# A change to a kernel

A Trainium2 kernel in Tile for eight cores. Each change is traced through the code before it is run; then its result is given, and at the end why.

## The inputs

From the reference program:

~~~python
D_MODEL = 2048
BATCH = 1
SEQ = 256
DEPTH = 1
S5_WIDTH = D_MODEL // 2
S5_GROUP = 16
S5_GROUPS = S5_WIDTH // S5_GROUP
S5_STATE = 64
LRU_WIDTH = D_MODEL // 2
LRU_BLOCKS = 16
LRU_BLOCK = LRU_WIDTH // LRU_BLOCKS
CONV_WIDTH = 4
LRU_C = 8.0
HEAD_DIM = 128
N_HEADS = 8
ATTN_WIDTH = N_HEADS * HEAD_DIM
Q_BLOCK = 128
N_BRANCH = 3
D_FF = 4 * D_MODEL
IN_COLS = S5_WIDTH + LRU_WIDTH + 3 * ATTN_WIDTH + N_BRANCH * D_MODEL
EPS = 1e-6
kernel_name = "hybrid_s5_rglru_stickbreak_gated"
~~~

The reference program's inputs, by name, type and shape, before any split over the cores:

~~~text
x: bfloat16 [1, 256, 2048]
norm_mix_g: bfloat16 [1, 2048]
w_in: bfloat16 [1, 2048, 11264]
b_gate: bfloat16 [1, 6144]
s5_lam_re: bfloat16 [1, 64, 64]
s5_lam_im: bfloat16 [1, 64, 64]
s5_log_dt: bfloat16 [1, 64]
s5_b_re: bfloat16 [1, 64, 64, 16]
s5_b_im: bfloat16 [1, 64, 64, 16]
s5_c_re: bfloat16 [1, 64, 16, 64]
s5_c_im: bfloat16 [1, 64, 16, 64]
s5_d: bfloat16 [1, 1024]
s5_w_glu: bfloat16 [1, 1024, 1024]
s5_b_glu: bfloat16 [1, 1024]
lru_conv_w: bfloat16 [1, 4, 1024]
lru_conv_b: bfloat16 [1, 1024]
lru_w_r: bfloat16 [1, 16, 64, 64]
lru_b_r: bfloat16 [1, 16, 64]
lru_w_i: bfloat16 [1, 16, 64, 64]
lru_b_i: bfloat16 [1, 16, 64]
lru_lambda: bfloat16 [1, 1024]
w_br_s5: bfloat16 [1, 1024, 2048]
w_br_lru: bfloat16 [1, 1024, 2048]
w_br_attn: bfloat16 [1, 1024, 2048]
w_out: bfloat16 [1, 2048, 2048]
norm_mlp_g: bfloat16 [1, 2048]
w_up: bfloat16 [1, 2048, 8192]
w_down: bfloat16 [1, 8192, 2048]
final_norm_g: bfloat16 [2048]
~~~

## The kernel

This version passes the check below. Parts that the changes do not touch are left out, as marked.

~~~python
import contextlib
import itertools
import math
from concourse import mybir, bass
bf = mybir.dt.bfloat16
f32 = mybir.dt.float32
i32 = mybir.dt.int32
AX = ("core_a", "core_b", "hbm")
OP = mybir.AluOpType
AF = mybir.ActivationFunctionType
MAGIC = 12582912.0
TWO_PI = 2.0 * math.pi
def input_shard_spec():
    return {
        "s5_lam_re": (None, AX, None), "s5_lam_im": (None, AX, None), "s5_log_dt": (None, AX),
        "s5_b_re": (None, AX, None, None), "s5_b_im": (None, AX, None, None),
        "s5_c_re": (None, AX, None, None), "s5_c_im": (None, AX, None, None),
        "s5_d": (None, AX), "s5_w_glu": (None, None, AX), "s5_b_glu": (None, AX),
        "lru_conv_w": (None, None, AX), "lru_conv_b": (None, AX),
        "lru_w_r": (None, AX, None, None), "lru_b_r": (None, AX, None),
        "lru_w_i": (None, AX, None, None), "lru_b_i": (None, AX, None), "lru_lambda": (None, AX),
        "w_br_s5": (None, None, AX), "w_br_lru": (None, None, AX), "w_br_attn": (None, None, AX),
# ... lines 23 to 25 left out
def kernel(tc, ins, outs):
    nc = tc.nc
    out = outs[0]
    with contextlib.ExitStack() as st:
# ... lines 30 to 37 left out
        def G(shape, dt, name):
            return pool.tile(shape, dt, name=name)
        def P(shape, dt, name, bufs=1):
            return prep.tile(shape, dt, name=name, bufs=bufs)
        def T(shape, dt, name, bufs=1):
            return (late or early).tile(shape, dt, name=name, bufs=bufs)
        BANKS = {"a": 3, "b": 2, "c": 3}
        ring = itertools.cycle("acacacbb")
        def ps(shape, dt=f32, tag=None):
            tag = tag or next(ring)
            return pp.tile(shape, dt, name="ps" + tag, tag="ps" + tag, bufs=BANKS[tag])
        def W(shape, name, offset):
            return wpool.tile(shape, bf, name=name, offset=offset)
        st.enter_context(tc.manual_schedule(engines={mybir.EngineType.PE, mybir.EngineType.Pool, mybir.EngineType.SP}))
        ge_all = G([128, 8, 256], bf, "ge_all")
        y_all = [G([128, 8, 256], bf, f"y_all{b}") for b in range(3)]
        m_all = [G([128, 8, 2, 128], bf, f"m_all{h}") for h in range(2)]
        hg_all = [G([128, 8, 2, 128], bf, f"hg_all{h}") for h in range(2)]
        shared = [ge_all, *y_all, *m_all, *hg_all]
        V = nc.vector
        ident = G([128, 128], bf, "ident")
        nc.gpsimd.memset(ident[:], 1.0)
        nc.gpsimd.affine_select(out=ident[:], in_=ident[:], pattern=[[-1, 128]], compare_op=OP.is_equal, fill=0.0, base=0, channel_multiplier=1)
        ti = T([128, 64], i32, "ti")
        nc.gpsimd.iota(ti[:], pattern=[[1, 64]], base=0, channel_multiplier=0)
        tf = T([128, 64], f32, "tf")
        nc.vector.tensor_copy(out=tf[:], in_=ti[:])
        mC = T([128, 2], f32, "mC")
        mi = T([128, 2], i32, "mi")
        nc.gpsimd.iota(mi[:], pattern=[[16, 2]], base=0, channel_multiplier=1)
        V.tensor_scalar(out=mi[:], in0=mi[:], scalar1=16, scalar2=None, op0=OP.bitwise_and)
        V.tensor_scalar(out=mC[:], in0=mi[:], scalar1=0, scalar2=None, op0=OP.is_equal)
        mB = T([128, 2], f32, "mB")
        nc.gpsimd.memset(mB[:], 1.0)
        nc.gpsimd.affine_select(out=mB[:], in_=mB[:], pattern=[[-64, 2]], compare_op=OP.is_ge, fill=0.0, base=0, channel_multiplier=1)
        nc.gpsimd.affine_select(out=mB[:], in_=mB[:], pattern=[[64, 2]], compare_op=OP.is_ge, fill=0.0, base=63, channel_multiplier=-1)
        m4 = T([128, 4], f32, "m4")
        nc.gpsimd.memset(m4[:], 1.0)
# ... lines 76 to 85 left out
        SYNC = mybir.DependencyInfo(mybir.DependencyClass.Sync, mybir.DependencyReason.DATA)
        hist = []
        def load(dst, src, us, paced=True, hold=None):
            d = nc.sync.dma_start(out=dst, in_=src)
            if hold is not None:
                tc.add_manual_dep(d.ins, hold.ins.name, SYNC, reason="after the exchange is sent")
            if paced:
                acc = 0.0
                for i in range(len(hist) - 1, -1, -1):
                    if acc >= 2.4:
                        tc.add_manual_dep(d.ins, hist[i][0].ins.name, SYNC, reason="bounded DMA queue")
                        break
                    acc += hist[i][1]
            hist.append((d, us))
        x2 = ins["x"][0].rearrange("(h p) n -> p h n", p=128)
        xt = P([128, 2, 2048], bf, "xt")
# ... lines 102 to 106 left out
        wn = [W([128, 16, 128], f"wn{i}", 4096 * i) for i in range(5)]
        wg = [W([128, 16, 256], f"wg{i}", 20480 + 8192 * i) for i in range(3)]
        def load_n(i, parts=1, paced=True):
            n = 16 // parts
            for q in range(parts):
                load(wn[i][:, n * q:n * q + n], w_in[:, n * q:n * q + n, bass.ds(pid * 128 + 1024 * i, 128)], 2.92 / parts, paced)
        load_n(0, 2, False)
        RA = T([25, 128], bf, "RA")
        RB = T([17, 128], bf, "RB")
# ... lines 116 to 133 left out
        for i in (2, 1, 0):
            if i == 1:
                load(wglu[:], ins["s5_w_glu"][0].rearrange("(j p) n -> p j n", p=128), 1.46)
            for q in range(2):
                load(wg[i][:, 8 * q:8 * q + 8], w_in[:, 8 * q:8 * q + 8, bass.ds(pid * 256 + 5120 + 2048 * i, 256)], 1.6)
        wbr = [G([128, 8, 256], bf, f"wbr{i}") for i in range(3)]
        for i, n in ((2, "w_br_attn"), (1, "w_br_lru"), (0, "w_br_s5")):
            load(wbr[i][:], ins[n][0].rearrange("(j p) n -> p j n", p=128), 1.6)
        xo = G([128, 2, 256], bf, "xo")
        load(xo[:], x2[:, :, bass.ds(pid * 256, 256)], 0.4)
        wout = G([128, 16, 256], bf, "wout")
        wo = ins["w_out"][0].rearrange("(j p) n -> p j n", p=128)
        for q in range(2):
            load(wout[:, 8 * q:8 * q + 8], wo[:, 8 * q:8 * q + 8], 1.6)
        wup = G([128, 16, 1024], bf, "wup")
        wu = ins["w_up"][0].rearrange("(j p) n -> p j n", p=128)
        def load_up(q, hold=None, parts=(0, 1)):
            for k in parts:
                load(wup[:, 8 * k:8 * k + 8, 256 * q:256 * q + 256], wu[:, 8 * k:8 * k + 8, 256 * q:256 * q + 256], 1.6, hold=hold if k == parts[0] else None)
        wdn = [W([128, 2, 8, 256], f"wdn{q}", (0, 8192, 20480, 28672)[q]) for q in range(4)]
        wd = ins["w_down"][0].rearrange("(r m p) n -> p r m n", p=128, m=8)
        def load_dn(q):
            for k in range(2):
                load(wdn[q][:, k], wd[:, :, 2 * q + k], 1.6)
        warm = ps([128, 128], tag="c")
        for _ in range(70):
            nc.tensor.matmul(warm[:], lhsT=ident[:], rhs=ident[:], start=True, stop=True)
        NOSYNC = mybir.DependencyInfo(mybir.DependencyClass.NoSync, mybir.DependencyReason.DATA)
        def after(inst, *prev):
            for p in prev:
                tc.add_manual_dep(inst.ins, p.ins.name, NOSYNC, reason="issue order")
            return inst
        R3 = T([4, 2, 64], bf, "R3")
        nc.vector.tensor_copy(out=R3[:], in_=ldt[:].unsqueeze(2).to_broadcast([4, 2, 64]))
        pT = ps([128, 29], bf, tag="b")
        nc.tensor.transpose(out=pT[:, 4:29], in_=RA[:], identity=ident[0:25, 0:25])
        nc.tensor.transpose(out=pT[:, 0:4], in_=R3[:].rearrange("a b c -> a (b c)"), identity=ident[0:4, 0:4])
        pc = G([128, 29], f32, "pc")
        V.tensor_copy(out=pc[:], in_=pT[:])
        g1 = lambda j: pc[:, 4 + j:5 + j]
        ss = T([128, 2, 2], f32, "ss")
        junk = P([128, 1024], bf, "junk")
        junk2 = P([128, 1024], bf, "junk2")
        sq_i = None
        for h in range(2):
            sq_i = nc.scalar.activation(out=junk[:], in_=xt[:, h, 1024:2048], func=AF.Square, scale=2048 ** -0.5, accum_out=ss[:, h, 0:1])
            V.scalar_tensor_tensor(out=junk2[:], in0=xt[:, h, 0:1024], scalar=1.0 / 2048, in1=xt[:, h, 0:1024], op0=OP.mult, op1=OP.mult, accum_out=ss[:, h, 1:2])
        ms = T([128, 2], f32, "ms")
        rstd1 = T([128, 2], f32, "rstd1")
        diag = T([128, 2, 128], bf, "diag")
        xT = G([128, 16, 256], bf, "xT")
        for h in range(2):
            V.tensor_scalar(out=ms[:, h:h + 1], in0=ss[:, h, 0:1], scalar1=ss[:, h, 1:2], scalar2=1e-6, op0=OP.add, op1=OP.add)
            pw_i = nc.gpsimd.tensor_tensor(out=rstd1[:, h:h + 1], in0=ms[:, h:h + 1], in1=neghalf[:, 0:1], op=OP.pow)
            V.tensor_scalar(out=diag[:, h], in0=ident[:], scalar1=rstd1[:, h:h + 1], scalar2=None, op0=OP.mult)
        def late_dma(out, in_):
            after(nc.gpsimd.dma_start(out=out, in_=in_), pw_i)
        late_dma(out=RB[9:10, :], in_=ins["s5_d"][:])
        late_dma(out=RB[10:14, :], in_=ins["lru_conv_w"][0])
# ... lines 193 to 202 left out
        S = lambda i: sp[:, i, :]
        dt_, zr, fr = S(0), S(1), S(2)
        after(nc.scalar.activation(out=dt_, in_=ldtc, func=AF.Exp), tbl0)
        V.tensor_tensor(out=zr, in0=lre, in1=dt_, op=OP.mult)
        pw = T([128, 3, 5, 4], f32, "pw")
        jb = tf[:, 0:5].unsqueeze(2).to_broadcast([128, 5, 4])
        V.tensor_tensor(out=pw[:, 2], in0=jb, in1=zr.unsqueeze(1).to_broadcast([128, 5, 4]), op=OP.mult)
# ... lines 210 to 213 left out
        V.scalar_tensor_tensor(out=la[:, 0:1], in0=lam, scalar=-1.0, in1=lam, op0=OP.mult, op1=OP.max)
        after(nc.scalar.activation(out=la[:, 1:2], in_=la[:, 0:1], func=AF.Exp, scale=-1.0), tbl0)
        ln_i = nc.scalar.activation(out=la[:, 2:3], in_=la[:, 1:2], func=AF.Ln, bias=1.0)
        tbl1 = after(nc.scalar.preload_act_table_set("silu_and_others"), rj_i, ln_i, sq_i)
        V.scalar_tensor_tensor(out=S(3), in0=lim, scalar=1.0 / TWO_PI, in1=dt_, op0=OP.mult, op1=OP.mult)
        V.tensor_scalar(out=S(4), in0=S(3), scalar1=MAGIC, scalar2=MAGIC, op0=OP.add, op1=OP.subtract)
        V.tensor_tensor(out=fr, in0=S(3), in1=S(4), op=OP.subtract)
        V.tensor_tensor(out=pw[:, 0], in0=jb, in1=fr.unsqueeze(1).to_broadcast([128, 5, 4]), op=OP.mult)
        V.tensor_scalar(out=pw[:, 1], in0=pw[:, 0], scalar1=0.25, scalar2=None, op0=OP.add)
        rnd0 = T([128, 2, 5, 4], f32, "rnd0")
        V.tensor_scalar(out=rnd0[:], in0=pw[:, 0:2], scalar1=MAGIC, scalar2=MAGIC, op0=OP.add, op1=OP.subtract)
        V.tensor_tensor(out=rnd0[:], in0=pw[:, 0:2], in1=rnd0[:], op=OP.subtract)
        KS = TWO_PI * (1 - 1e-7)
        tr = T([128, 2, 5, 4], f32, "tr")
        i1 = after(nc.scalar.activation(out=S(5), in_=fr, func=AF.Sin, scale=math.pi), tbl1)
        i2 = after(nc.scalar.activation(out=S(6), in_=zr, func=AF.Tanh, scale=0.5), tbl1)
        i3 = after(nc.scalar.activation(out=tr[:], in_=rnd0[:], func=AF.Sin, scale=KS), tbl1)
        lp = T([128, 2, 5, 4], f32, "lp")
        V.tensor_tensor(out=lp[:], in0=rj[:].unsqueeze(1).to_broadcast([128, 2, 5, 4]), in1=tr[:], op=OP.mult)
        lpr, lpi = lp[:, 1], lp[:, 0]
        V.tensor_tensor(out=S(13), in0=lre, in1=lre, op=OP.mult)
        V.tensor_tensor(out=S(14), in0=lim, in1=lim, op=OP.mult)
        V.tensor_tensor(out=S(13), in0=S(13), in1=S(14), op=OP.add)
        V.reciprocal(out=S(14), in_=S(13))
        V.tensor_scalar(out=S(7), in0=S(6), scalar1=-1.0, scalar2=1.0, op0=OP.mult, op1=OP.add)
        V.reciprocal(out=S(8), in_=S(7))
        V.scalar_tensor_tensor(out=S(9), in0=S(6), scalar=2.0, in1=S(8), op0=OP.mult, op1=OP.mult)
        V.scalar_tensor_tensor(out=S(10), in0=S(5), scalar=-2.0, in1=S(5), op0=OP.mult, op1=OP.mult)
        V.scalar_tensor_tensor(out=S(11), in0=S(10), scalar=1.0, in1=S(9), op0=OP.add, op1=OP.mult)
        nre, nim = S(12), lpi[:, 1]
        V.tensor_tensor(out=nre, in0=S(11), in1=S(10), op=OP.add)
        V.tensor_tensor(out=S(15), in0=nre, in1=lre, op=OP.mult)
        V.tensor_tensor(out=S(16), in0=nim, in1=lim, op=OP.mult)
        V.tensor_tensor(out=S(17), in0=nim, in1=lre, op=OP.mult)
        V.tensor_tensor(out=S(18), in0=nre, in1=lim, op=OP.mult)
        V.tensor_tensor(out=S(15), in0=S(15), in1=S(16), op=OP.add)
        V.tensor_tensor(out=S(17), in0=S(17), in1=S(18), op=OP.subtract)
        kap = T([128, 2, 4], f32, "kap")
        V.tensor_tensor(out=kap[:, 0], in0=S(15), in1=S(14), op=OP.mult)
        V.tensor_tensor(out=kap[:, 1], in0=S(17), in1=S(14), op=OP.mult)
        kl = T([128, 2, 4, 4], f32, "kl")
        klt = T([128, 2, 4, 4], f32, "klt")
        kb = lambda i: kap[:, i].unsqueeze(1).to_broadcast([128, 4, 4])
        V.tensor_tensor(out=kl[:, 0], in0=kb(0), in1=lpr[:, 0:4], op=OP.mult)
        V.tensor_tensor(out=klt[:, 0], in0=kb(1), in1=lpi[:, 0:4], op=OP.mult)
        V.tensor_tensor(out=kl[:, 1], in0=kb(0), in1=lpi[:, 0:4], op=OP.mult)
        V.tensor_tensor(out=klt[:, 1], in0=kb(1), in1=lpr[:, 0:4], op=OP.mult)
        V.tensor_tensor(out=kl[:, 0], in0=kl[:, 0], in1=klt[:, 0], op=OP.subtract)
        V.tensor_tensor(out=kl[:, 1], in0=kl[:, 1], in1=klt[:, 1], op=OP.add)
        pu = ps([128, 256], tag="c")
        def u_mm(j):
            nc.tensor.matmul(pu[:], lhsT=wn[0][:, j], rhs=xT[:, j], start=(j == 0), stop=(j == 15))
        for j in range(16):
            px = ps([128, 256], tag="a")
            for h in range(2):
                nc.tensor.matmul(px[:, 128 * h:128 * h + 128], lhsT=xt[:, h, 128 * j:128 * j + 128], rhs=diag[:, h], start=True, stop=True)
            if j % 2:
                xt_i = V.tensor_scalar(out=xT[:, j], in0=px[:], scalar1=g1(j), scalar2=None, op0=OP.mult)
            else:
                nc.scalar.activation(out=xT[:, j], in_=px[:], func=AF.Copy, scale=g1(j))
            if j > 2:
                u_mm(j - 3)
        for j in range(13, 16):
            u_mm(j)
        us = T([128, 256], bf, "us")
        nc.scalar.activation(out=us[:], in_=pu[:], func=AF.Copy)
        def proj(w, c0=0, rev=False):
            p = ps([128, 256], tag="a")
            for j in range(16):
                nc.tensor.matmul(p[:], lhsT=w[:, j, c0:c0 + 128], rhs=xT[:, j], start=(j == 0), stop=(j == 15))
            return p
        pbb = P([128, 2, 4, 4, 16], f32, "pbb")
        t4 = P([128, 2, 4, 4, 16], f32, "t4")
        bb = lambda i: Bn[:, i].unsqueeze(1).to_broadcast([128, 4, 4, 16])
        lb = lambda i: kl[:, i].unsqueeze(3).to_broadcast([128, 4, 4, 16])
        pbe = P([128, 2, 16, 2, 16], bf, "pbe")
        nc.gpsimd.tensor_tensor(out=pbb[:, 1], in0=bb(0), in1=lb(1), op=OP.mult)
        V.tensor_tensor(out=t4[:, 1], in0=bb(1), in1=lb(0), op=OP.mult)
        nc.gpsimd.tensor_tensor(out=pbb[:, 1], in0=pbb[:, 1], in1=t4[:, 1], op=OP.add)
        V.tensor_tensor(out=pbb[:, 0], in0=bb(0), in1=lb(0), op=OP.mult)
        V.tensor_tensor(out=t4[:, 0], in0=bb(1), in1=lb(1), op=OP.mult)
        V.tensor_tensor(out=pbb[:, 0], in0=pbb[:, 0], in1=t4[:, 0], op=OP.subtract)
        for i in range(2):
            src = pbb[:, i].rearrange("p j k c -> p (j k) c")
            V.tensor_scalar(out=pbe[:, i, :, 0], in0=src, scalar1=mB[:, 0:1], scalar2=None, op0=OP.mult)
            nc.scalar.activation(out=pbe[:, i, :, 1], in_=src, func=AF.Copy, scale=mB[:, 1:2])
        pbf = pbe[:].rearrange("p i (j k) g c -> p i j k (g c)", j=4)
        u4k = T([128, 4, 256], bf, "u4k")
        for k in range(4):
            V.tensor_scalar(out=u4k[:, k], in0=us[:], scalar1=m4[:, k:k + 1], scalar2=None, op0=OP.mult)
        cexp = P([128, 2, 2, 64], bf, "cexp")
        for g in range(2):
            after(V.tensor_scalar(out=cexp[:, :, g], in0=Cn[:], scalar1=mC[:, g:g + 1], scalar2=None, op0=OP.mult), xt_i)
        pct = ps([128, 2, 4, 32], tag="b")
        for i in range(2):
            nc.tensor.matmul(pct[:, i].rearrange("p a b -> p (a b)"), lhsT=cexp[:, i].rearrange("p a b -> p (a b)"), rhs=ident[:], start=True, stop=True)
        ct = P([128, 2, 4, 32], f32, "ct")
        nc.scalar.activation(out=ct[:], in_=pct[:], func=AF.Copy)
        cpad = P([128, 2, 640], bf, "cpad")
        nc.gpsimd.memset(cpad[:], 0.0)
        for i in range(2):
            nc.scalar.activation(out=cpad[:, i].rearrange("p (k s) -> p k s", s=160)[:, :, 0:32], in_=pct[:, i], func=AF.Copy, scale=(1.0, -1.0)[i])
        ph = P([128, 2, 4, 64], f32, "ph")
        rnd = P([128, 2, 4, 64], f32, "rnd")
        V.tensor_tensor(out=ph[:, 0], in0=tf[:].unsqueeze(1).to_broadcast([128, 4, 64]), in1=rnd0[:, 0, 4].unsqueeze(2).to_broadcast([128, 4, 64]), op=OP.mult)
        V.tensor_scalar(out=ph[:, 1], in0=ph[:, 0], scalar1=0.25, scalar2=None, op0=OP.add)
        V.tensor_scalar(out=rnd[:], in0=ph[:], scalar1=MAGIC, scalar2=MAGIC, op0=OP.add, op1=OP.subtract)
        V.tensor_tensor(out=rnd[:], in0=ph[:], in1=rnd[:], op=OP.subtract)
        tab = T([128, 2, 4, 64], bf, "tab")
        tab_i = after(nc.scalar.activation(out=tab[:], in_=rnd[:], func=AF.Sin, scale=KS), tbl1)
        after(nc.scalar.preload_act_table_set("gelu_apprx_tanh_and_others"), tab_i, i1, i2, i3)
        nc.vector.tensor_scalar(out=la[:, 3:4], in0=lam, scalar1=-1.0, scalar2=0.0, op0=OP.mult, op1=OP.max)
        nc.vector.tensor_scalar(out=la[:, 4:5], in0=la[:, 3:4], scalar1=la[:, 2:3], scalar2=-4.0, op0=OP.add, op1=OP.mult)
        mlru = la[:, 4:5]
        V.tensor_scalar(out=la[:, 5:6], in0=mlru, scalar1=2.0, scalar2=None, op0=OP.mult)
        mlru2 = la[:, 5:6]
        dec = T([128, 4, 2, 64], f32, "dec")
        nc.gpsimd.tensor_copy(out=dec[:].rearrange("p k i m -> p k (i m)"), in_=rj[:, 4].unsqueeze(2).to_broadcast([128, 4, 128]))
        nc.gpsimd.memset(dec[:, :, :, 0:1], 0.0)
        cab = T([128, 2, 4, 4, 32], bf, "cab")
        u4 = P([128, 2, 4, 4, 32], f32, "u4")
        cb4 = lambda i: ct[:, i].unsqueeze(1).to_broadcast([128, 4, 4, 32])
        lb4 = lambda i: lp[:, 1 - i, 1:5].unsqueeze(3).to_broadcast([128, 4, 4, 32])
        nc.gpsimd.tensor_tensor(out=u4[:, 0], in0=cb4(0), in1=lb4(0), op=OP.mult)
        nc.gpsimd.tensor_tensor(out=u4[:, 1], in0=cb4(1), in1=lb4(1), op=OP.mult)
        nc.gpsimd.tensor_tensor(out=cab[:, 0], in0=u4[:, 0], in1=u4[:, 1], op=OP.subtract)
        u5 = P([128, 2, 4, 4, 32], f32, "u5")
        nc.gpsimd.tensor_tensor(out=u5[:, 0], in0=cb4(0), in1=lb4(1), op=OP.mult)
        nc.gpsimd.tensor_tensor(out=u5[:, 1], in0=cb4(1), in1=lb4(0), op=OP.mult)
        nc.gpsimd.tensor_tensor(out=cab[:, 1], in0=u5[:, 0], in1=u5[:, 1], op=OP.add)
        cst = contextlib.ExitStack()
        cc = cst.enter_context(tc.collective(replica_groups=[list(range(8))], shared_outs=[t[:] for t in shared], sems=len(shared)))
        sems = iter(cc.sems)
        def exch(dst, src, **kw):
            sem = next(sems)
            inc = cc.remote_dma_broadcast_einops(dst, src, remote_sem=sem, **kw)
            trig = cc.last_trigger
            cc.wait_inc(sem, inc, acquire=[dst])
            return trig
        qk = T([128, 2, 256], bf, "qk")
        def qkproj(i):
            p = proj(wn[2 + i])
            if i == 0:
                nc.scalar.activation(out=qk[:, i], in_=p[:], func=AF.Copy)
            else:
                V.tensor_copy(out=qk[:, i], in_=p[:])
        qkproj(0)
        bT = T([128, 2, 4, 128], bf, "bT")
        for i in range(2):
            pb = ps([128, 4, 128], tag="b")
            for j in range(4):
                for k in range(4):
                    nc.tensor.matmul(pb[32 * k:32 * k + 32, j], lhsT=pbf[:, i, j, k], rhs=ident[:], start=True, stop=True, tile_position=(0, 32 * k))
            if i:
                V.tensor_copy(out=bT[:, i], in_=pb[:])
            else:
                nc.scalar.activation(out=bT[:, i], in_=pb[:], func=AF.Copy)
        qkproj(1)
        pT = ps([128, 17], bf, tag="c")
        nc.tensor.transpose(out=pT[:], in_=RB[:], identity=ident[0:17, 0:17])
        pd = G([128, 17], f32, "pd")
        V.tensor_copy(out=pd[:], in_=pT[:])
        hb = G([128, 12], f32, "hb")
        V.tensor_scalar(out=hb[:, 0:9], in0=pd[:, 0:9], scalar1=0.5, scalar2=None, op0=OP.mult)
        V.tensor_scalar(out=hb[:, 9:11], in0=pd[:, 15:17], scalar1=0.5, scalar2=None, op0=OP.mult)
        g2 = lambda c: pd[:, 6 + c:7 + c]
        dg = T([128, 128], bf, "dg")
        V.tensor_scalar(out=dg[:], in0=ident[:], scalar1=pd[:, 9:10], scalar2=None, op0=OP.mult)
# ... lines 382 to 392 left out
        V.tensor_tensor(out=mc[:], in0=pS[:], in1=cb, op=OP.mult)
        V.tensor_tensor(out=msn[:], in0=pS[:], in1=sb_, op=OP.mult)
        V.tensor_tensor(out=mc[:, :, 0], in0=mc[:, :, 0], in1=msn[:, :, 1], op=OP.add)
        V.tensor_tensor(out=mc[:, :, 1], in0=mc[:, :, 1], in1=msn[:, :, 0], op=OP.subtract)
        gs = T([128, 4, 2, 64], bf, "gs")
        fl = lambda t: t[:].rearrange("p a b c -> p (a b c)")
        V.tensor_tensor_scan(out=fl(gs), data0=fl(dec), data1=fl(mc), initial=0.0, op0=OP.mult, op1=OP.add)
        dc = T([128, 4, 2, 64], bf, "dc")
        ds = T([128, 4, 2, 64], bf, "ds")
        V.tensor_tensor(out=dc[:], in0=gs[:], in1=cb, op=OP.mult)
        V.tensor_tensor(out=ds[:], in0=gs[:], in1=sb_, op=OP.mult)
        V.tensor_tensor(out=dc[:, :, 0], in0=dc[:, :, 0], in1=ds[:, :, 1], op=OP.subtract)
        V.scalar_tensor_tensor(out=dc[:, :, 1], in0=dc[:, :, 1], scalar=-1.0, in1=ds[:, :, 0], op0=OP.mult, op1=OP.subtract)
# ... lines 406 to 418 left out
        py = ps([128, 4, 64], tag="b")
# ... lines 420 to 428 left out
        prs = contextlib.ExitStack()
        prep = prs.enter_context(tc.sbuf_pool(name="att", bufs=1, reuse_waits="tile"))
        ya = P([128, 256], bf, "ya")
        wts = {}
        def att_z(b):
            K = 128 * (b + 1)
# ... lines 435 to 448 left out
            wts[b] = wt
        def att_t(b):
            pt = ps([128, 2, 128], bf, tag="c")
            wT = P([128, 2, 128], bf, f"wT{b}")
            for kb in range(b + 1):
                nc.tensor.transpose(out=pt[:, kb], in_=wts[b][:, 128 * kb:128 * kb + 128], identity=ident[:])
            nc.scalar.activation(out=wT[:, :b + 1], in_=pt[:, :b + 1], func=AF.Copy)
            wts[b] = wT
        def att_o(b):
            po = ps([128, 128], tag="c")
            for kb in range(b + 1):
                nc.tensor.matmul(po[:], lhsT=vv[:, kb], rhs=wts[b][:, kb], start=(kb == 0), stop=(kb == b))
            nc.scalar.activation(out=ya[:, 128 * b:128 * b + 128], in_=po[:], func=AF.Copy)
# ... lines 462 to 466 left out
        V.tensor_scalar(out=xc[:], in0=pl[:], scalar1=cw(3), scalar2=pd[:, 14:15], op0=OP.mult, op1=OP.add)
# ... lines 468 to 470 left out
        V.scalar_tensor_tensor(out=xc[:, 3:], in0=pl[:, :253], scalar=cw(0), in1=xc[:, 3:], op0=OP.mult, op1=OP.add)
        V.tensor_copy(out=xcb[:], in_=xc[:])
        for j in range(4):
            for k in range(4):
                for i in range(2):
                    nc.tensor.matmul(py[32 * k:32 * k + 32, j, 1:64], lhsT=cab[:, i, j, k], rhs=dc[:, k, i, 0:63], start=False, stop=False, tile_position=(0, 32 * k))
        nc.tensor.matmul(py[:], lhsT=dg[:], rhs=usj, start=False, stop=True)
        ge = T([128, 256], bf, "ge")
        nc.scalar.activation(out=ge[:].rearrange("p (m j) -> p j m", j=4), in_=py[:], func=AF.Gelu_apprx_tanh)
        ge4 = T([128, 256], bf, "ge4")
        V.tensor_scalar(out=ge4[:], in0=ge[:], scalar1=0.25, scalar2=None, op0=OP.mult)
        exch(ge_all[:], ge[:], repeat="R p f -> S p R f")
        gt = G([128, 3, 2, 256], bf, "gt")
        def gate(b, c):
            p = proj(wg[b], 128 * c)
            nc.scalar.activation(out=gt[:, b, c], in_=p[:], func=AF.Tanh, scale=0.5, bias=hb[:, 2 * b + c:2 * b + c + 1])
        gate(2, 0)
        att_t(0)
        att_t(1)
        pri = ps([128, 2, 256], tag="c")
        tri = P([128, 2, 256], f32, "tri")
        for i in range(2):
            nc.tensor.matmul(pri[:, i], lhsT=wri[:, i].rearrange("p a b -> p (a b)"), rhs=xcb[:], start=True, stop=True)
            nc.scalar.activation(out=tri[:, i], in_=pri[:, i], func=AF.Tanh, scale=0.5, bias=hb[:, 9 + i:10 + i])
        tl = P([128, 256], f32, "tl")
        nc.scalar.activation(out=tl[:], in_=tri[:, 0], func=AF.Tanh, scale=mlru, bias=mlru)
        e2 = P([128, 2, 256], f32, "e2")
        nc.scalar.activation(out=e2[:, 1], in_=tri[:, 0], func=AF.Exp, scale=mlru2, bias=mlru2)
        nc.scalar.activation(out=e2[:, 0], in_=tri[:, 0], func=AF.Exp, scale=mlru, bias=mlru)
        s2l = P([128, 256], f32, "s2l")
        V.scalar_tensor_tensor(out=s2l[:], in0=e2[:, 1], scalar=1.0, in1=tl[:], op0=OP.add, op1=OP.mult)
        sq = P([128, 256], f32, "sq")
        nc.scalar.activation(out=sq[:], in_=s2l[:], func=AF.Sqrt, scale=-1.0)
        gx = P([128, 256], f32, "gx")
        V.scalar_tensor_tensor(out=gx[:], in0=tri[:, 1], scalar=1.0, in1=xc[:], op0=OP.add, op1=OP.mult)
        V.scalar_tensor_tensor(out=gx[:], in0=gx[:], scalar=0.25, in1=sq[:], op0=OP.mult, op1=OP.mult)
        yl = P([128, 256], bf, "yl")
        V.tensor_tensor_scan(out=yl[:], data0=e2[:, 0], data1=gx[:], initial=0.0, op0=OP.mult, op1=OP.add)
        gate(2, 1)
        att_o(0)
        att_o(1)
        exch(y_all[2][:], ya[:], repeat="R p f -> S p R f")
        gate(1, 0)
        exch(y_all[1][:], yl[:], repeat="R p f -> S p R f")
        pz = ps([128, 256], tag="b")
        for j in range(8):
            nc.tensor.matmul(pz[:], lhsT=wglu[:, j], rhs=ge_all[:, j], start=(j == 0), stop=(j == 7))
        tz = T([128, 256], bf, "tz")
        nc.scalar.activation(out=tz[:], in_=pz[:], func=AF.Tanh, scale=0.5, bias=hb[:, 8:9])
        ysf = T([128, 256], bf, "ysf")
        V.scalar_tensor_tensor(out=ysf[:], in0=tz[:], scalar=1.0, in1=ge4[:], op0=OP.add, op1=OP.mult)
        y0t = exch(y_all[0][:], ysf[:], repeat="R p f -> S p R f")
        gate(1, 1)
        gate(0, 0)
        gate(0, 1)
        prs.close()
        es.close()
        late = st.enter_context(tc.sbuf_pool(name="late", bufs=1, reuse_waits="tile"))
        fgb = T([128, 256], bf, "fgb")
        fgv = ins["final_norm_g"][bass.ds(pid * 256, 256)].rearrange("(a f) -> a f", a=1)
        hid_all = [[T([128, 8, 2, 128], bf, f"hid_all{m}{h}") for h in range(2)] for m in range(4)]
        sq_all = T([128, 8, 2], f32, "sq_all")
        fall = [W([128, 8, 258], f"fall{h}", 36864 + 4128 * h) for h in range(2)]
        hts = []
        hT = T([128, 2, 2, 128], bf, "hT")
        hgl = T([128, 2, 2, 128], bf, "hgl")
        load_up(0)
        load_up(1)
        load_up(2, y0t)
        trig = []
        for h in range(2):
            tsl = slice(128 * h, 128 * h + 128)
            mt = T([128, 3, 2, 128], bf, f"mt{h}")
            for b in (2, 1, 0):
                p = ps([128, 2, 128])
                for c in range(2):
                    for j in range(8):
                        nc.tensor.matmul(p[:, c], lhsT=wbr[b][:, j, 128 * c:128 * c + 128], rhs=y_all[b][:, j, tsl], start=(j == 0), stop=(j == 7))
                V.scalar_tensor_tensor(out=mt[:, b], in0=gt[:, b, :, tsl], scalar=1.0, in1=p[:], op0=OP.add, op1=OP.mult)
                if b == 1:
# ... lines 551 to 553 left out
            if h == 0:
                trig.append(mg_i)
            exch(m_all[h][:], mg[:], repeat="R p c f -> S p R c f")
        for h in range(2):
            ph2 = [ps([128, 128]) for _ in range(2)]
            for c in range(2):
                nc.tensor.matmul(ph2[c][:], lhsT=xo[:, h, 128 * c:128 * c + 128], rhs=ident[:], start=True, stop=False)
                for j in range(16):
                    nc.tensor.matmul(ph2[c][:], lhsT=wout[:, j, 128 * c:128 * c + 128], rhs=m_all[h][:, j // 2, j % 2], start=False, stop=(j == 15))
                hg_i = nc.scalar.activation(out=hgl[:, h, c], in_=ph2[c][:], func=AF.Copy, scale=g2(c))
            if h == 0:
                trig.append(hg_i)
            exch(hg_all[h][:], hgl[:, h], repeat="R p c f -> S p R c f")
            for c in range(2):
                V.tensor_copy(out=hT[:, h, c], in_=ph2[c][:])
        def h_tokens(h):
            pt = ps([128, 2, 128], bf)
            for c in range(2):
                nc.tensor.transpose(out=pt[:, c], in_=hT[:, h, c], identity=ident[:])
            ht = T([128, 256], bf, f"ht{h}")
            V.tensor_copy(out=ht[:], in_=pt[:].rearrange("p a b -> p (a b)"))
            hts.append(ht)
        load_up(3, trig[0], (0,))
        load_up(3, trig[1], (1,))
        for q in range(4):
            load_dn(q)
        nc.sync.dma_start(out=fgb[:], in_=fgv.to_broadcast([128, 256]))
        cst.close()
        shared = [*itertools.chain(*hid_all), sq_all, *fall]
        ring = itertools.cycle("ac")
        with tc.collective(replica_groups=[list(range(8))], shared_outs=[t[:] for t in shared], sems=len(shared)) as cc:
            sems = iter(cc.sems)
            junk = T([128, 256], bf, "junk")
            hid = T([128, 2, 8, 128], bf, "hid")
            sq_own = T([128, 2], f32, "sq_own")
            ri = T([128, 4], f32, "ri")
            def up(m, h):
                p = ps([128, 128])
                for j in range(16):
                    nc.tensor.matmul(p[:], lhsT=wup[:, j, 128 * m:128 * m + 128], rhs=hg_all[h][:, j // 2, j % 2], start=(j == 0), stop=(j == 15))
                rl = T([128, 128], bf, "rl", 2)
                nc.scalar.activation(out=rl[:], in_=p[:], func=AF.Relu)
                V.tensor_tensor(out=hid[:, h, m], in0=rl[:], in1=rl[:], op=OP.mult)
            def up2(q, h):
                up(2 * q, h)
                up(2 * q + 1, h)
                exch(hid_all[q][h][:], hid[:, h, 2 * q:2 * q + 2], repeat="R p c f -> S p R c f")
            po = [ps([128, 256], tag="b") for h in range(2)]
            def down(q, h):
                for i in range(2):
                    for r in range(8):
                        nc.tensor.matmul(po[h][:], lhsT=hid_all[q][h][:, r, i], rhs=wdn[q][:, i, r], start=(q + r + i == 0), stop=(q == 3 and r == 7 and i == 1))
            def finish(h):
                h2 = T([128, 256], f32, f"h2{h}")
                rf = T([128, 4], f32, f"rf{h}")
                fo = T([128, 258], bf, f"fo{h}")
                V.scalar_tensor_tensor(out=h2[:], in0=po[h][:], scalar=ri[:, 2 + h:3 + h], in1=hts[h][:], op0=OP.mult, op1=OP.add)
                nc.scalar.activation(out=junk[:], in_=h2[:], func=AF.Square, accum_out=rf[:, 3:4])
                V.tensor_tensor(out=fo[:, 0:256], in0=h2[:], in1=fgb[:], op=OP.mult)
                V.tensor_copy(out=fo[:, 256:257], in_=rf[:, 3:4])
                V.tensor_tensor(out=fo[:, 257:258], in0=rf[:, 3:4], in1=fo[:, 256:257], op=OP.subtract)
                exch(fall[h][:], fo[:], repeat="R p f -> S p R f")
                V.tensor_reduce(out=rf[:, 0:1], in_=fall[h][:, :, 256:258], axis=mybir.AxisListType.XY, op=OP.add)
                V.tensor_scalar(out=rf[:, 1:2], in0=rf[:, 0:1], scalar1=1.0 / 2048, scalar2=1e-6, op0=OP.mult, op1=OP.add)
                nc.gpsimd.tensor_tensor(out=rf[:, 2:3], in0=rf[:, 1:2], in1=neghalf[:, 0:1], op=OP.pow)
                fin = T([128, 8, 256], bf, f"fin{h}")
                ov = out[0, 128 * h:128 * h + 128, :].rearrange("p (a b) -> p a b", a=8)
                V.tensor_scalar(out=fin[:, 0:5], in0=fall[h][:, 0:5, 0:256], scalar1=rf[:, 2:3], scalar2=None, op0=OP.mult)
                nc.scalar.activation(out=fin[:, 5:8], in_=fall[h][:, 5:8, 0:256], func=AF.Copy, scale=rf[:, 2:3])
                nc.sync.dma_start(out=ov[:, 0:5], in_=fin[:, 0:5])
                nc.sync.dma_start(out=ov[:, 5:8], in_=fin[:, 5:8])
            for q, h in ((0, 0), (1, 0), (0, 1), (1, 1)):
                up2(q, h)
            for h in range(2):
                h_tokens(h)
                nc.scalar.activation(out=junk[:], in_=hts[h][:], func=AF.Square, accum_out=sq_own[:, h:h + 1])
            exch(sq_all[:], sq_own[:], repeat="R p f -> S p R f")
            for q, h in ((2, 0), (2, 1), (3, 0), (3, 1)):
                up2(q, h)
            V.tensor_reduce(out=ri[:, 0:2], in_=sq_all[:].rearrange("p r h -> p h r"), axis=mybir.AxisListType.X, op=OP.add)
            V.tensor_scalar(out=ri[:, 0:2], in0=ri[:, 0:2], scalar1=1.0 / 2048, scalar2=1e-6, op0=OP.mult, op1=OP.add)
            V.reciprocal(out=ri[:, 2:4], in_=ri[:, 0:2])
# ... lines 636 to 642 left out
~~~

## The check

Each version is built for the chip and then run in the instruction-level simulator with its race detector on. The run must end, and the outputs must be finite and agree with the reference within bounds. A version can fail by a data race, a semaphore race, a deadlock, NaN or inf, wrong values, a read of memory that it has not written, or a refusal by the build. The simulator fills memory that was never written with NaN and refuses most reads of bytes that still belong to an earlier tile. Tile gives a tile its slot at its first write; tiles of one tag take their slots in the order in which the code first writes them, while other ready work may be reordered; a deadlock over slots is found when the kernel is built.

## Change 1, to the kernel above

~~~diff
--- before.py
+++ after.py
@@ -52,8 +52,14 @@
         ge_all = G([128, 8, 256], bf, "ge_all")
         y_all = [G([128, 8, 256], bf, f"y_all{b}") for b in range(3)]
         m_all = [G([128, 8, 2, 128], bf, f"m_all{h}") for h in range(2)]
-        hg_all = [G([128, 8, 2, 128], bf, f"hg_all{h}") for h in range(2)]
-        shared = [ge_all, *y_all, *m_all, *hg_all]
+        hgf = [G([128, 8 * 258], bf, f"hg_all{h}") for h in range(2)]
+        hg_all = [t[:, 0:2048].rearrange("p (r c f) -> p r c f", r=8, c=2) for t in hgf]
+        fall = [t[:].rearrange("p (r f) -> p r f", r=8) for t in hgf]
+        hid3 = [G([128, 8, 2, 128], bf, f"hid3{h}") for h in range(2)]
+        v4 = lambda t: t[:].rearrange("p r (c f) -> p r c f", c=2)
+        hid_all = [[v4(ge_all), v4(y_all[1])], [v4(y_all[0]), v4(y_all[2])], [t[:] for t in m_all], [t[:] for t in hid3]]
+        sq_all = G([128, 8, 2], f32, "sq_all")
+        shared = [ge_all, *y_all, *m_all, *hgf, *hid3, sq_all]
         V = nc.vector
         ident = G([128, 128], bf, "ident")
         nc.gpsimd.memset(ident[:], 1.0)
@@ -143,8 +149,7 @@
         load(xo[:], x2[:, :, bass.ds(pid * 256, 256)], 0.4)
         wout = G([128, 16, 256], bf, "wout")
         wo = ins["w_out"][0].rearrange("(j p) n -> p j n", p=128)
-        for q in range(2):
-            load(wout[:, 8 * q:8 * q + 8], wo[:, 8 * q:8 * q + 8], 1.6)
+        load(wout[:, 0:8], wo[:, 0:8], 1.6)
         wup = G([128, 16, 1024], bf, "wup")
         wu = ins["w_up"][0].rearrange("(j p) n -> p j n", p=128)
         def load_up(q, hold=None, parts=(0, 1)):
@@ -172,12 +177,11 @@
         V.tensor_copy(out=pc[:], in_=pT[:])
         g1 = lambda j: pc[:, 4 + j:5 + j]
         ss = T([128, 2, 2], f32, "ss")
-        junk = P([128, 1024], bf, "junk")
-        junk2 = P([128, 1024], bf, "junk2")
+        junk, junk2 = (t[:].rearrange("p r c f -> p (r c f)")[:, 0:1024] for t in hid3)
         sq_i = None
         for h in range(2):
-            sq_i = nc.scalar.activation(out=junk[:], in_=xt[:, h, 1024:2048], func=AF.Square, scale=2048 ** -0.5, accum_out=ss[:, h, 0:1])
-            V.scalar_tensor_tensor(out=junk2[:], in0=xt[:, h, 0:1024], scalar=1.0 / 2048, in1=xt[:, h, 0:1024], op0=OP.mult, op1=OP.mult, accum_out=ss[:, h, 1:2])
+            sq_i = nc.scalar.activation(out=junk, in_=xt[:, h, 1024:2048], func=AF.Square, scale=2048 ** -0.5, accum_out=ss[:, h, 0:1])
+            V.scalar_tensor_tensor(out=junk2, in0=xt[:, h, 0:1024], scalar=1.0 / 2048, in1=xt[:, h, 0:1024], op0=OP.mult, op1=OP.mult, accum_out=ss[:, h, 1:2])
         ms = T([128, 2], f32, "ms")
         rstd1 = T([128, 2], f32, "rstd1")
         diag = T([128, 2, 128], bf, "diag")
@@ -267,7 +271,7 @@
             px = ps([128, 256], tag="a")
             for h in range(2):
                 nc.tensor.matmul(px[:, 128 * h:128 * h + 128], lhsT=xt[:, h, 128 * j:128 * j + 128], rhs=diag[:, h], start=True, stop=True)
-            if j % 2:
+            if j % 2 and j < 15:
                 xt_i = V.tensor_scalar(out=xT[:, j], in0=px[:], scalar1=g1(j), scalar2=None, op0=OP.mult)
             else:
                 nc.scalar.activation(out=xT[:, j], in_=px[:], func=AF.Copy, scale=g1(j))
@@ -304,18 +308,10 @@
         cexp = P([128, 2, 2, 64], bf, "cexp")
         for g in range(2):
             after(V.tensor_scalar(out=cexp[:, :, g], in0=Cn[:], scalar1=mC[:, g:g + 1], scalar2=None, op0=OP.mult), xt_i)
-        pct = ps([128, 2, 4, 32], tag="b")
-        for i in range(2):
-            nc.tensor.matmul(pct[:, i].rearrange("p a b -> p (a b)"), lhsT=cexp[:, i].rearrange("p a b -> p (a b)"), rhs=ident[:], start=True, stop=True)
-        ct = P([128, 2, 4, 32], f32, "ct")
-        nc.scalar.activation(out=ct[:], in_=pct[:], func=AF.Copy)
-        cpad = P([128, 2, 640], bf, "cpad")
-        nc.gpsimd.memset(cpad[:], 0.0)
-        for i in range(2):
-            nc.scalar.activation(out=cpad[:, i].rearrange("p (k s) -> p k s", s=160)[:, :, 0:32], in_=pct[:, i], func=AF.Copy, scale=(1.0, -1.0)[i])
         ph = P([128, 2, 4, 64], f32, "ph")
         rnd = P([128, 2, 4, 64], f32, "rnd")
-        V.tensor_tensor(out=ph[:, 0], in0=tf[:].unsqueeze(1).to_broadcast([128, 4, 64]), in1=rnd0[:, 0, 4].unsqueeze(2).to_broadcast([128, 4, 64]), op=OP.mult)
+        ph_i = V.tensor_tensor(out=ph[:, 0], in0=tf[:].unsqueeze(1).to_broadcast([128, 4, 64]), in1=rnd0[:, 0, 4].unsqueeze(2).to_broadcast([128, 4, 64]), op=OP.mult)
+        after(ph_i, xt_i)
         V.tensor_scalar(out=ph[:, 1], in0=ph[:, 0], scalar1=0.25, scalar2=None, op0=OP.add)
         V.tensor_scalar(out=rnd[:], in0=ph[:], scalar1=MAGIC, scalar2=MAGIC, op0=OP.add, op1=OP.subtract)
         V.tensor_tensor(out=rnd[:], in0=ph[:], in1=rnd[:], op=OP.subtract)
@@ -327,6 +323,42 @@
         mlru = la[:, 4:5]
         V.tensor_scalar(out=la[:, 5:6], in0=mlru, scalar1=2.0, scalar2=None, op0=OP.mult)
         mlru2 = la[:, 5:6]
+        cst = contextlib.ExitStack()
+        cc = cst.enter_context(tc.collective(replica_groups=[list(range(8))], shared_outs=[t[:] for t in shared], sems=16))
+        sems = iter(cc.sems)
+        def exch(dst, src, **kw):
+            sem = next(sems)
+            inc = cc.remote_dma_broadcast_einops(dst, src, remote_sem=sem, **kw)
+            trig = cc.last_trigger
+            cc.wait_inc(sem, inc, acquire=[dst])
+            return trig
+        group = []
+        def exch_group(dst, src, last, **kw):
+            if not group:
+                group.append([next(sems), 0, []])
+            sem, inc, dsts = group[0]
+            inc += cc.remote_dma_broadcast_einops(dst, src, remote_sem=sem, **kw)
+            group[0] = [sem, inc, dsts + [dst]]
+            if last:
+                cc.wait_inc(sem, inc, acquire=dsts + [dst])
+                group.clear()
+        qk = T([128, 2, 256], bf, "qk")
+        def qkproj(i):
+            p = proj(wn[2 + i])
+            if i == 0:
+                nc.scalar.activation(out=qk[:, i], in_=p[:], func=AF.Copy)
+            else:
+                V.tensor_copy(out=qk[:, i], in_=p[:])
+        qkproj(0)
+        pct = ps([128, 2, 4, 32], tag="b")
+        for i in range(2):
+            nc.tensor.matmul(pct[:, i].rearrange("p a b -> p (a b)"), lhsT=cexp[:, i].rearrange("p a b -> p (a b)"), rhs=ident[:], start=True, stop=True)
+        ct = P([128, 2, 4, 32], f32, "ct")
+        nc.scalar.activation(out=ct[:], in_=pct[:], func=AF.Copy)
+        cpad = P([128, 2, 640], bf, "cpad")
+        nc.gpsimd.memset(cpad[:], 0.0)
+        for i in range(2):
+            nc.scalar.activation(out=cpad[:, i].rearrange("p (k s) -> p k s", s=160)[:, :, 0:32], in_=pct[:, i], func=AF.Copy, scale=(1.0, -1.0)[i])
         dec = T([128, 4, 2, 64], f32, "dec")
         nc.gpsimd.tensor_copy(out=dec[:].rearrange("p k i m -> p k (i m)"), in_=rj[:, 4].unsqueeze(2).to_broadcast([128, 4, 128]))
         nc.gpsimd.memset(dec[:, :, :, 0:1], 0.0)
@@ -337,27 +369,9 @@
         nc.gpsimd.tensor_tensor(out=u4[:, 0], in0=cb4(0), in1=lb4(0), op=OP.mult)
         nc.gpsimd.tensor_tensor(out=u4[:, 1], in0=cb4(1), in1=lb4(1), op=OP.mult)
         nc.gpsimd.tensor_tensor(out=cab[:, 0], in0=u4[:, 0], in1=u4[:, 1], op=OP.subtract)
-        u5 = P([128, 2, 4, 4, 32], f32, "u5")
-        nc.gpsimd.tensor_tensor(out=u5[:, 0], in0=cb4(0), in1=lb4(1), op=OP.mult)
-        nc.gpsimd.tensor_tensor(out=u5[:, 1], in0=cb4(1), in1=lb4(0), op=OP.mult)
-        nc.gpsimd.tensor_tensor(out=cab[:, 1], in0=u5[:, 0], in1=u5[:, 1], op=OP.add)
-        cst = contextlib.ExitStack()
-        cc = cst.enter_context(tc.collective(replica_groups=[list(range(8))], shared_outs=[t[:] for t in shared], sems=len(shared)))
-        sems = iter(cc.sems)
-        def exch(dst, src, **kw):
-            sem = next(sems)
-            inc = cc.remote_dma_broadcast_einops(dst, src, remote_sem=sem, **kw)
-            trig = cc.last_trigger
-            cc.wait_inc(sem, inc, acquire=[dst])
-            return trig
-        qk = T([128, 2, 256], bf, "qk")
-        def qkproj(i):
-            p = proj(wn[2 + i])
-            if i == 0:
-                nc.scalar.activation(out=qk[:, i], in_=p[:], func=AF.Copy)
-            else:
-                V.tensor_copy(out=qk[:, i], in_=p[:])
-        qkproj(0)
+        nc.gpsimd.tensor_tensor(out=u4[:, 0], in0=cb4(0), in1=lb4(1), op=OP.mult)
+        nc.gpsimd.tensor_tensor(out=u4[:, 1], in0=cb4(1), in1=lb4(0), op=OP.mult)
+        nc.gpsimd.tensor_tensor(out=cab[:, 1], in0=u4[:, 0], in1=u4[:, 1], op=OP.add)
         bT = T([128, 2, 4, 128], bf, "bT")
         for i in range(2):
             pb = ps([128, 4, 128], tag="b")
@@ -487,6 +501,7 @@
         gate(2, 0)
         att_t(0)
         att_t(1)
+        gate(2, 1)
         pri = ps([128, 2, 256], tag="c")
         tri = P([128, 2, 256], f32, "tri")
         for i in range(2):
@@ -506,7 +521,6 @@
         V.scalar_tensor_tensor(out=gx[:], in0=gx[:], scalar=0.25, in1=sq[:], op0=OP.mult, op1=OP.mult)
         yl = P([128, 256], bf, "yl")
         V.tensor_tensor_scan(out=yl[:], data0=e2[:, 0], data1=gx[:], initial=0.0, op0=OP.mult, op1=OP.add)
-        gate(2, 1)
         att_o(0)
         att_o(1)
         exch(y_all[2][:], ya[:], repeat="R p f -> S p R f")
@@ -528,15 +542,11 @@
         late = st.enter_context(tc.sbuf_pool(name="late", bufs=1, reuse_waits="tile"))
         fgb = T([128, 256], bf, "fgb")
         fgv = ins["final_norm_g"][bass.ds(pid * 256, 256)].rearrange("(a f) -> a f", a=1)
-        hid_all = [[T([128, 8, 2, 128], bf, f"hid_all{m}{h}") for h in range(2)] for m in range(4)]
-        sq_all = T([128, 8, 2], f32, "sq_all")
-        fall = [W([128, 8, 258], f"fall{h}", 36864 + 4128 * h) for h in range(2)]
         hts = []
         hT = T([128, 2, 2, 128], bf, "hT")
         hgl = T([128, 2, 2, 128], bf, "hgl")
+        load(wout[:, 8:16], wo[:, 8:16], 1.6, hold=y0t)
         load_up(0)
-        load_up(1)
-        load_up(2, y0t)
         trig = []
         for h in range(2):
             tsl = slice(128 * h, 128 * h + 128)
@@ -563,7 +573,7 @@
                 hg_i = nc.scalar.activation(out=hgl[:, h, c], in_=ph2[c][:], func=AF.Copy, scale=g2(c))
             if h == 0:
                 trig.append(hg_i)
-            exch(hg_all[h][:], hgl[:, h], repeat="R p c f -> S p R c f")
+            hg_t = exch(hg_all[h], hgl[:, h], repeat="R p c f -> S p R c f")
             for c in range(2):
                 V.tensor_copy(out=hT[:, h, c], in_=ph2[c][:])
         def h_tokens(h):
@@ -573,16 +583,15 @@
             ht = T([128, 256], bf, f"ht{h}")
             V.tensor_copy(out=ht[:], in_=pt[:].rearrange("p a b -> p (a b)"))
             hts.append(ht)
-        load_up(3, trig[0], (0,))
-        load_up(3, trig[1], (1,))
+        load_up(1, trig[0], (0,))
+        load_up(1, trig[1], (1,))
+        load_up(2, hg_t)
+        load_up(3)
         for q in range(4):
             load_dn(q)
         nc.sync.dma_start(out=fgb[:], in_=fgv.to_broadcast([128, 256]))
-        cst.close()
-        shared = [*itertools.chain(*hid_all), sq_all, *fall]
         ring = itertools.cycle("ac")
-        with tc.collective(replica_groups=[list(range(8))], shared_outs=[t[:] for t in shared], sems=len(shared)) as cc:
-            sems = iter(cc.sems)
+        with cst:
             junk = T([128, 256], bf, "junk")
             hid = T([128, 2, 8, 128], bf, "hid")
             sq_own = T([128, 2], f32, "sq_own")
@@ -597,7 +606,7 @@
             def up2(q, h):
                 up(2 * q, h)
                 up(2 * q + 1, h)
-                exch(hid_all[q][h][:], hid[:, h, 2 * q:2 * q + 2], repeat="R p c f -> S p R c f")
+                exch_group(hid_all[q][h], hid[:, h, 2 * q:2 * q + 2], (q, h) in ((1, 0), (1, 1), (2, 1), (3, 0), (3, 1)), repeat="R p c f -> S p R c f")
             po = [ps([128, 256], tag="b") for h in range(2)]
             def down(q, h):
                 for i in range(2):
@@ -612,7 +621,7 @@
                 V.tensor_tensor(out=fo[:, 0:256], in0=h2[:], in1=fgb[:], op=OP.mult)
                 V.tensor_copy(out=fo[:, 256:257], in_=rf[:, 3:4])
                 V.tensor_tensor(out=fo[:, 257:258], in0=rf[:, 3:4], in1=fo[:, 256:257], op=OP.subtract)
-                exch(fall[h][:], fo[:], repeat="R p f -> S p R f")
+                exch(fall[h], fo[:], repeat="R p f -> S p R f")
                 V.tensor_reduce(out=rf[:, 0:1], in_=fall[h][:, :, 256:258], axis=mybir.AxisListType.XY, op=OP.add)
                 V.tensor_scalar(out=rf[:, 1:2], in0=rf[:, 0:1], scalar1=1.0 / 2048, scalar2=1e-6, op0=OP.mult, op1=OP.add)
                 nc.gpsimd.tensor_tensor(out=rf[:, 2:3], in0=rf[:, 1:2], in1=neghalf[:, 0:1], op=OP.pow)
~~~

### Trace

1. Hunks, in order.
   - Shared list: `hgf` [128, 2064] bf holds `hg_all` and `fall`; new `hid3`; `hid_all` becomes views of `ge_all`, `y_all`, `m_all`, `hid3`; `sq_all` becomes persistent.
   - `wout`: second half loaded later.
   - `junk`, `junk2` become views of `hid3`.
   - `j == 15` goes to ScalarE, so `xt_i` is j=13.
   - `pct`, `ct`, `cpad` move behind `qkproj(0)`; `ph_i` gets an issue edge.
   - The collective opens earlier with 16 semaphores; `exch_group` added.
   - `u5` gone, `u4` reused.
   - `gate(2, 1)` moves before `pri`.
   - Late receive tiles gone; `load_up` order and holds change.
   - `hg_all[h]` and `fall[h]` lose their `[:]`.
   - `cst.close()` and the second collective go; `with cst:` remains.
   - `up2` uses `exch_group`.

2. Shapes. `t[:, 0:2048]` splits into r=8, c=2, f=128, and 8*2*128 = 2048. `hgf` gives r=8, f=258 for `fall`, and 8*258 = 2064. `v4` turns [128, 8, 256] into [128, 8, 2, 128], matching "S p R c f". `hid_all[q][h][:, r, i]` is then [128, 128], as `down` needs. The junk views take the first 1024 of 2048 flat elements. No consumer is left with a wrong rank.

3. Semaphore count. Before the final phase: `ge_all`, `y_all[2]`, `y_all[1]`, `y_all[0]` (4), `m_all` (6), `hg_all` (8). Groups: (0,0)+(1,0) is 9; (0,1)+(1,1) is 10; `sq_all` 11; (2,0)+(2,1) 12; (3,0) 13; (3,1) 14; `fall` 15 and 16. `sems=16` is met exactly, so `next(sems)` never runs dry.

4. Can a grouped wait pass on the wrong increments? `inc +=` sums both broadcasts and `wait_inc(sem, inc, acquire=dsts + [dst])` waits for the sum. The Trainium skill warns that two transfers sharing one semaphore make intermediate counts meaningless; here only the full total is waited on, and each semaphore has a single group. The `sq_all` exchange falls after `group.clear()`, so it does not split a pair. Closed by the total.

5. The removed second collective takes with it the boundary between phases. Could core r write `hid_all[0][0]` into core s's `ge_all` while s still reads it? r's send needs `up(0,0)`, which reads all eight slices of `hg_all[0]`, one sent by s. s sends it after `hgl[:, 0]`, evacuated after the h=0 `ph2` matmuls. PE is in `manual_schedule`, and s's `pz` reads of `ge_all` precede them; the TensorE page states that matmuls complete in program order. The chain orders the write after the read.

6. The same for `y_all[0]` as `hid_all[1][0]`, sent on h=0 data only: does s still have h=1 reads of it? The `mt` loop runs h=0 and h=1 entirely before the `ph2` loop, so the last read `rhs=y_all[b][:, j, tsl]` with h=1 precedes the first `ph2` matmul. `y_all[1]` and `y_all[2]` go with h=1, which is later still. Ordered.

7. `m_all[0]` becomes `hid_all[2][0]`. Its readers are the h=0 `ph2` matmuls, j 0..15, c 0 and 1. s's `hgl[:, 0]` needs both c groups, and the send of (2,0) on r needs s's slice. `m_all[1]` follows from `hg_all[1]` likewise. Before the collective is entered with it in `shared_outs`, `hid3` is touched locally only by the two square passes; its remote writers come after.

8. `fall[0]` over `hg_all[0]`: r sends `fo` after `h2`, which needs `po[0]` with its stop at q=3, r=7, i=1. That needs s's `hid_all[3][0]` slice, produced by `up(6,0)` and `up(7,0)`, s's last reads of `hg_all[0]`. For h=1, `up(7,1)` precedes s's (3,1) send. Ordered too. The calls of `down` and `finish` fall in omitted lines; the data dependence does not rely on them.

9. Is any tile read before written? `wout[:, 8:16]` is loaded before the `ph2` reads are written in code, so the dependency is recorded. `hg_t` is the trigger of h=1, returned by `exch`, the kind of object `y0t` already was. `sq_all` and both columns 256 and 257 of `fall` are filled by all eight senders before reduction.

10. Deadlock over SP. Order: `wout` half (waits `y0t`), `load_up(0)`, `load_up(1)` halves (wait `mg_i` of h=0, then `hg_i` of h=0), `load_up(2)` (waits `hg_t`), `load_up(3)`, `load_dn`. `y0t` needs `wglu`, queued earlier. `hg_i` needs all of `wout`, already issued. `hg_t` needs h=1 `ph2`, with no later load. The `up` matmuls come after those on PE. No cycle.

11. PSUM slots. In the printed lines, tag b order up to `py` stays `pT`, `pct`, `pb`, `pb`, `py`; `pct` is released by ScalarE reads that need only `cpad` memset on Pool. Tag a: `gate(2, 1)` moves earlier, three slots; each gate's own tile is freed by one Tanh whose operands `hb` exist. The `pri` slot of tag c is unaffected. None blocks.

12. Earlier collective entry on Pool: instructions after it include the `cpad` memset and `cab`. Entry needs earlier uses of the shared tiles, such as the squares, none of which needs those later Pool instructions. `cab` now waits on `pct` behind `qkproj(0)`, needing `wn[2]` from SP, which is queued independently. Closed.

13. `u4` reuse: the second products overwrite `u4[:, 0]` after `cab[:, 0]` read it; the same tile name carries the write-after-read, and Tile emits the waits. All operands are SBUF, legal for GpSimd; `ct` was copied from PSUM by ScalarE. `after(ph_i, xt_i)` is a backward edge on one engine, since j=13 is written earlier.

14. Space. Persistent growth: `hgf` 64 bytes, `hid3` 8192, `sq_all` 64, less 64 for the removed `fall` tiles at the end of the `W` pool, so 8256. In the prep phase `junk` and `junk2` return 4096 and `u5` 2*4*4*32*4 = 4096; net 64. The attention phase grows by the full 8256, but its pool replaces the larger prep pool; the late phase loses 32768 of receive tiles. Pool definitions are omitted, so the total cannot be formed.

15. Weighing. No place leads to a failure. The riskiest new access is the remote write of `hid_all[1][0]` into `y_all[0]` with no phase boundary; it is closed by `rhs=hg_all[h][:, j // 2, j % 2]`, whose slices each peer sends after its own `y_all` reads. Doubt remains over space and over how the builder treats a shared output received twice. The forecast is that the version passes.

Verdict before the run: it passes the check (chance of passing: 79 in 100).

### Result

The version passed the check.

## Why change 1 passed

A near version deadlocked:

~~~text
concourse.bass_interp.DeadlockException: Deadlock detected!
Tile junk_292 (needed by I-294, InstActivation from kernel.py::184) is waiting for a slot of tag 'offset=20480 bytes=2048 bufs=1 align_bytes=32' of pool 'wp' (bufs=1); live tiles on the bytes of that tag's free slots: wg0_164.
Tile junk2_293 (needed by I-295, InstTensorScalarPtr from kernel.py::185) is waiting for a slot of tag 'offset=22528 bytes=2048 bufs=1 align_bytes=32' of pool 'wp' (bufs=1); live tiles on the bytes of that tag's free slots: wg0_164.
If tiles on the same bytes must be live at the same time, give one of them other bytes, for example with offset= or a larger ring window.
[cut]
~~~

From that version to this one (the hunks that bear on the fault; 3 others are left out):

~~~diff
--- before.py
+++ after.py
@@ -178,10 +178,9 @@
         g1 = lambda j: pc[:, 4 + j:5 + j]
         ss = T([128, 2, 2], f32, "ss")
-        junk = W([128, 1024], "junk", 20480)
-        junk2 = W([128, 1024], "junk2", 22528)
+        junk, junk2 = (t[:].rearrange("p r c f -> p (r c f)")[:, 0:1024] for t in hid3)
         sq_i = None
         for h in range(2):
-            sq_i = nc.scalar.activation(out=junk[:], in_=xt[:, h, 1024:2048], func=AF.Square, scale=2048 ** -0.5, accum_out=ss[:, h, 0:1])
-            V.scalar_tensor_tensor(out=junk2[:], in0=xt[:, h, 0:1024], scalar=1.0 / 2048, in1=xt[:, h, 0:1024], op0=OP.mult, op1=OP.mult, accum_out=ss[:, h, 1:2])
+            sq_i = nc.scalar.activation(out=junk, in_=xt[:, h, 1024:2048], func=AF.Square, scale=2048 ** -0.5, accum_out=ss[:, h, 0:1])
+            V.scalar_tensor_tensor(out=junk2, in0=xt[:, h, 0:1024], scalar=1.0 / 2048, in1=xt[:, h, 0:1024], op0=OP.mult, op1=OP.mult, accum_out=ss[:, h, 1:2])
         ms = T([128, 2], f32, "ms")
         rstd1 = T([128, 2], f32, "rstd1")
@@ -290,5 +291,5 @@
         bb = lambda i: Bn[:, i].unsqueeze(1).to_broadcast([128, 4, 4, 16])
         lb = lambda i: kl[:, i].unsqueeze(3).to_broadcast([128, 4, 4, 16])
-        pbe = W([128, 2, 16, 2, 16], "pbe", 24576)
+        pbe = P([128, 2, 16, 2, 16], bf, "pbe")
         nc.gpsimd.tensor_tensor(out=pbb[:, 1], in0=bb(0), in1=lb(1), op=OP.mult)
         V.tensor_tensor(out=t4[:, 1], in0=bb(1), in1=lb(0), op=OP.mult)
~~~

The easiest break shown by a run is the home of the square passes' discarded output. The near version put it in `W([128, 1024], "junk", 20480)` and `W([128, 1024], "junk2", 22528)`. `wg[0]` sits at offset 20480 and takes 16 * 256 * 2 = 8192 bytes, up to 28672, so both tiles lie inside it. The message names `wg0_164` live on those bytes while I-294 and I-295 wait. `wg[0]` frees only after `gate(0, 0)` and `gate(0, 1)`; those read `xT`, which needs `diag`, `rstd1` and `ss`, the `accum_out` of the two blocked instructions. This closing of the cycle is likely, since the message names only the holder and the waiters.

Here `junk, junk2` are views of `hid3`, persistent tiles with their own bytes, so no slot is awaited. The near version's `pbe` at 24576 (2048 bytes) also lay inside `wg[0]`; the part of the message shown does not name it. This version takes it from `P`. The kernel before the change had `junk` in `P` as well.

The remote writes into `hid3` come late: a peer's `hid_all[3]` send needs `hg_all` slices that this core sends long after its square passes. The rule is the message's: tiles live together need different bytes.

On a chip. No chip run of this version is shown, and a pass in the simulator leaves that open.

The trace in hindsight. The forecast was right. Steps 5 to 7 decided it: each buffer that `hid_all` reuses is ordered by the `hg_all` slices, and step 7 covers `hid3`; `fall` over `hg_all` is ordered by the `hid_all[3]` slices, as step 8 says. The trace never asked where the `junk` bytes come from against `wg[0]`, the near version's fault.

Step 14 is false in "the late phase loses 32768 of receive tiles": the eight `hid_all` tiles give 32768 and `sq_all` another 64, so 32832. "the larger prep pool" there is a guess. Step 11's tag order and step 8's calls of `down` and `finish` rest on left-out lines. Step 4 is loose in saying that `wait_inc` waits: the call only declares the count and executes nothing, and this core's later reads and writes of the `acquire=` buffers wait for it. Step 12's account of collective entry is a guess. The pass settles space, and that a buffer received twice builds and passes.

To carry over. When scratch is moved onto the bytes of a prefetched weight, check whether that weight's last reader depends on the instruction that writes the scratch. When it is moved into a receive buffer, trace which local data every remote sender must first have received.
